# A change to a kernel

A Trainium2 kernel in raw Bass. Each change is traced through the code before it is run; then its result is given, and at the end why.

## The inputs

From the reference program:

~~~python
D_MODEL = 1024
BATCH = 1
SEQ = 256
DEPTH = 2
CHUNK = 64
Q_BLOCK = 128
HEAD_DIM = 64
A_HEADS = 8
A_KV_HEADS = 2
A_WINDOW = 128
A_WINDOW_CHUNKS = A_WINDOW // CHUNK
B_HEADS = 8
FORGET_BIAS_INIT = 2.0
C_HEADS = D_MODEL // (2 * HEAD_DIM)
A_Q = A_HEADS * HEAD_DIM
A_KV = A_KV_HEADS * HEAD_DIM
B_W = B_HEADS * HEAD_DIM
EVEN_IN = A_Q + 2 * A_KV + 3 * B_W + B_HEADS
EVEN_MIX = A_Q + B_W
C_QK = 2 * C_HEADS * HEAD_DIM
C_V = C_HEADS * 2 * HEAD_DIM
ODD_IN = 2 * C_QK + C_V
D_FF = 2816
N_EXPERTS = 8
TOP_K = 2
D_FF_EXPERT = 3584
MOE_BLOCK = 256
N_EVEN = (DEPTH + 1) // 2
N_ODD = DEPTH // 2
ALPHA = (2.0 * DEPTH) ** 0.25
BETA = (8.0 * DEPTH) ** -0.25
LN_EPS = 1e-5
RMS_EPS = 1e-5
NEG_INF = -1e30
kernel_name = "hybrid_swa_fox_diffattn_moe_deepnorm"
_drawn_inputs = setup_inputs
def setup_inputs(seed: int = 0) -> dict:
    key = jax.random.key(seed)
    ks = iter(jax.random.split(key, 32))
    def nrm(shape, scale):
        return scale * jax.random.normal(next(ks), shape, jnp.float32)
    D = D_MODEL
    return {
        "x": nrm((BATCH, SEQ, D), 1.0),
        "e_w_in": nrm((N_EVEN, D, EVEN_IN), D ** -0.5),
        "e_b_forget": FORGET_BIAS_INIT + nrm((N_EVEN, B_HEADS), 0.1),
        "e_sinks": nrm((N_EVEN, A_HEADS), 0.5),
        "e_w_out": nrm((N_EVEN, EVEN_MIX, D), BETA * EVEN_MIX ** -0.5),
        "e_ln1_g": 1.0 + nrm((N_EVEN, D), 0.02),
        "e_ln1_b": nrm((N_EVEN, D), 0.02),
        "e_w_gate": nrm((N_EVEN, D, D_FF), D ** -0.5),
        "e_w_up": nrm((N_EVEN, D, D_FF), D ** -0.5),
        "e_w_down": nrm((N_EVEN, D_FF, D), BETA * D_FF ** -0.5),
        "e_ln2_g": 1.0 + nrm((N_EVEN, D), 0.02),
        "e_ln2_b": nrm((N_EVEN, D), 0.02),
        "o_w_in": nrm((N_ODD, D, ODD_IN), D ** -0.5),
        "o_lambda_q1": nrm((N_ODD, HEAD_DIM), 0.1),
        "o_lambda_k1": nrm((N_ODD, HEAD_DIM), 0.1),
        "o_lambda_q2": nrm((N_ODD, HEAD_DIM), 0.1),
        "o_lambda_k2": nrm((N_ODD, HEAD_DIM), 0.1),
        "o_subln_g": 1.0 + nrm((N_ODD, 2 * HEAD_DIM), 0.02),
        "o_w_out": nrm((N_ODD, C_V, D), BETA * C_V ** -0.5),
        "o_ln1_g": 1.0 + nrm((N_ODD, D), 0.02),
        "o_ln1_b": nrm((N_ODD, D), 0.02),
        "o_w_router": nrm((N_ODD, D, N_EXPERTS), D ** -0.5),
        "o_w_gate": nrm((N_ODD, N_EXPERTS, D, D_FF_EXPERT), D ** -0.5),
        "o_w_up": nrm((N_ODD, N_EXPERTS, D, D_FF_EXPERT), D ** -0.5),
        "o_w_down": nrm((N_ODD, N_EXPERTS, D_FF_EXPERT, D), BETA * D_FF_EXPERT ** -0.5),
        "o_ln2_g": 1.0 + nrm((N_ODD, D), 0.02),
        "o_ln2_b": nrm((N_ODD, D), 0.02),
    }
def setup_inputs(seed=0):
    import zlib
    import numpy as np
    out = dict(_drawn_inputs(seed))
    spreads = {}
    factors = {'e_b_forget': 64.0,
     'e_sinks': 8.0,
     'o_lambda_q1': 3.264,
     'o_lambda_k1': 5.007,
     'o_lambda_q2': 3.233,
     'o_lambda_k2': 4.407,
     'o_subln_g': 7.521,
     'o_ln2_g': 7.793,
     'o_ln2_b': 7.844}
    for name, (base, spread) in spreads.items():
        noise = np.random.default_rng([zlib.crc32(name.encode()), seed]).standard_normal(out[name].shape)
        drawn = base * np.exp(spread * noise) if base else spread * noise
        out[name] = __import__('jax').numpy.asarray(drawn.astype(out[name].dtype))
    for name, factor in factors.items():
        out[name] = (out[name] * factor).astype(out[name].dtype)
    return out
~~~

## The kernel

This version passes the check below. Parts that the changes do not touch are left out, as marked.

~~~python
from contextlib import ExitStack
import numpy as np
import concourse.bass as bass
from concourse import mybir
ALU = mybir.AluOpType
ACT = mybir.ActivationFunctionType
AX_X = mybir.AxisListType.X
F32 = mybir.dt.float32
F32R = mybir.dt.float32r
I32 = mybir.dt.int32
P = 128
D = 1024
TOK = 256
TB = TOK // P
KT = D // P
CHUNK = 64
DH = 64
HEADS = 8
A_Q, A_KV, B_W = 512, 128, 512
D_FF = 2816
N_EXP = 8
D_FFE = 3584
ALPHA = 4.0 ** 0.25
EPS = 1e-5
LAMBDA_INIT = 0.8 - 0.6 * float(np.exp(-0.3))
BIG = 3.0e38
UNIT = 2048
FC = D_FF // 256
EC = D_FFE // 512
U_IN_E, U_OUT, U_FFN, U_IN_O = 10, 4, 3 * FC, 12
K_OUT_E = U_IN_E
K_FFN = K_OUT_E + U_OUT
K_IN_O = K_FFN + U_FFN
K_OUT_O = K_IN_O + U_IN_O
N_DENSE = K_OUT_O + U_OUT
PER_EXP = 6 * EC
SPLIT_AHEAD = 3
N_MOE = N_EXP * PER_EXP
N_PASS1 = N_MOE + SPLIT_AHEAD
DENSE_SLOTS = 7
SLOTS = 14
assert N_DENSE % DENSE_SLOTS == 0 and PER_EXP % SLOTS == 0
assert N_DENSE % SPLIT_AHEAD == 0 and PER_EXP % SPLIT_AHEAD == 0
FFN_ORDER = []
for _c in range(FC):
    FFN_ORDER += [("gate", _c), ("up", _c)] + ([("down", _c - 1)] if _c else [])
FFN_ORDER.append(("down", FC - 1))
# ... lines 48 to 63 stand in the diff
GROUPS = [("A", 0, 0), ("A", 1, 0), ("B", 0, 0), ("B", 1, 0),
          ("C", 0, 0), ("C", 1, 0), ("C", 0, 1), ("C", 1, 1)]
TR_BEFORE = [0]
for _kind, _qblk, _map in GROUPS:
    TR_BEFORE.append(TR_BEFORE[-1] + (2 * (_qblk + 1) if _kind != "C" or _map == 1 else 0))
WARM_START, WARM_FIRST, WARM_NORM = 9, 6, 12
WARM_ROUTE = 2
WARM_TURN = 4
def hidden_after(what, c):
    if what == "up" and c in (0, FC - 1):
        return c
    if what == "down" and c + 1 < FC - 1:
        return c + 1
    return None
def slope(h):
    return 2.0 ** (-(h + 1))
def dense_slot(k):
    if k < N_DENSE:
        return k % DENSE_SLOTS, k // DENSE_SLOTS + 1
    return moe_slot(k - N_DENSE)
def moe_slot(m):
    s = (m + DENSE_SLOTS) % SLOTS
# ... lines 86 to 92 stand in the diff
    with ExitStack() as ctx:
        def sb(name, shape, dt=F32):
            return ctx.enter_context(nc.sbuf_tensor(name, shape, dt))
        def sem(name):
            return ctx.enter_context(nc.semaphore(name))
        raw = sb("raw", [P, SLOTS * UNIT])
        whi = sb("whi", [P, SPLIT_AHEAD, UNIT], F32R)
        wlo = sb("wlo", [P, SPLIT_AHEAD, UNIT], F32R)
        x = sb("x", [P, TB, D])
        acc = sb("acc", [P, TB, D])
        xt = sb("xt", [P, KT, 2, TOK], F32R)
        xth, xtl = xt[:, :, 0, :], xt[:, :, 1, :]
        hth = sb("hth", [P, 512], F32R)
        htl = sb("htl", [P, 512], F32R)
        htmp = sb("htmp", [P, 512])
        work = sb("work", [P, 1280])
        con = sb("con", [P, C_END])
        wr = sb("wr", [P, KT, N_EXP])
        ohot_t = sb("ohot_t", [P, TOK], F32R)
        mx = sb("mx", [P, 2, 8])
        negm = sb("negm", [P, 2, 8])
        sm = sb("sm", [P, 4, 8])
        den = sb("den", [P, 2, 8])
        rec = sb("rec", [P, 2, 8])
        snk = sb("snk", [P, 3, 8])
        logf = sb("logf", [P, TB, 8])
        cumtok = sb("cumtok", [P, TB, 8])
        biasb = sb("biasb", [P, 8, BIAS_W])
        stats = sb("stats", [P, TB, 6])
        var = sb("var", [P, 2, 8])
        std = sb("std", [P, 2, 8])
        eps = sb("eps", [P, 1])
        lam = sb("lam", [P, 4])
        sub_g = sb("sub_g", [P, 1])
        posm = sb("posm", [P, TB, 17])
        gates = sb("gates", [P, TB, 17])
        flag = sb("flag", [1, 1], I32)
        slot_tok = sb("slot_tok", [P, 1], I32)
        cum_rows = nc.dram_tensor("cum_rows", (8, TOK), F32, kind="Internal").ap()
        pick_row = mx[:, 0, 0:2 * TB].bitcast(I32)
        pick_gate = rec[:, 0, 0:2 * TB]
        y_rows = nc.dram_tensor("y_rows", (N_EXP * P, D), F32, kind="Internal").ap()
        x_slots = nc.dram_tensor("x_slots", (N_EXP * P, D), F32, kind="Internal").ap()
        x_to = sb("x_to", [P, 2 * TB], I32)
        x_rows = nc.dram_tensor("x_rows", (TOK, D), F32, kind="Internal").ap()
        extra = raw[:, DENSE_SLOTS * UNIT:]
        qa = extra[:, 0:1024].rearrange("p (b t) -> p b t", t=TOK)
        ka = extra[:, 1024:1536].rearrange("p (b t) -> p b t", t=TOK)
        qb = extra[:, 1536:2560].rearrange("p (b t) -> p b t", t=TOK)
        kb = extra[:, 2560:3584].rearrange("p (b t) -> p b t", t=TOK)
        ve = extra[:, 3584:4864].rearrange("p (t n) -> p t n", t=TB)
        fz = extra[:, 5376:5520].rearrange("p (i n) -> p i n", n=16)
        qo = extra[:, 0:2048].rearrange("p (b t) -> p b t", t=TOK)
        ko = extra[:, 2048:4096].rearrange("p (b t) -> p b t", t=TOK)
        vo = extra[:, 4096:6144].rearrange("p (t n) -> p t n", t=TB)
        S = [extra[:, 6144 + 2048 * i:8192 + 2048 * i].rearrange("p (h n) -> p h n", h=8) for i in range(2)]
        spare = biasb[:, :, :].rearrange("p h n -> p (h n)")
        xg = spare[:, 2048:3072]
        PT2 = [extra[:, 10240 + 2048 * i:12288 + 2048 * i].rearrange("p (k n) -> p k n", k=2) for i in range(2)]
        PT = 2 * PT2 + [None, None, PT2[0], PT2[1]]
        PROB = 2 * S + [S[0], extra[:, 12288:14336].rearrange("p (h n) -> p h n", h=8), S[1], S[1]]
        def hidden(c):
            if c < FC - 1:
                return [t[:, :].rearrange("p (k n) -> p k n", k=2) for t in (hth, htl)]
            return xth[:, 0:2, :], xtl[:, 0:2, :]
        cum_t = biasb[0:8, 0, 0:TOK]
        cum_all = extra[:, 12288:14336].rearrange("p (h t) -> p h t", h=8)
        gb_extra = extra[:, 12288:14336].rearrange("p (i n) -> p i n", i=2)
        gb_last = raw[:, LAST_SLOT * UNIT:(LAST_SLOT + 1) * UNIT].rearrange("p (i n) -> p i n", i=2)
        y = work[:, 0:1024]
        gate_sum = htmp[:, :].rearrange("p (k n) -> p k n", k=2)
        up_sum = work[:, 256:768].rearrange("p (k n) -> p k n", k=2)
        picked = [spare[:, D * i:D * i + D] for i in range(3)] + [y]
        xo = raw[:, (LAST_SLOT + 1) * UNIT:(LAST_SLOT + 2) * UNIT].rearrange("p (t n) -> p t n", t=TB)
        bias = work[:, 0:B_END]
        xt_plain = [spare[:, 2048 - D * tb:3072 - D * tb].rearrange("p (k n) -> p k n", k=KT) for tb in range(TB)]
        lam_in = extra[:, 5520:5712].rearrange("p (i n) -> p i n", n=DH)
        lam_in2 = biasb[:, 0, 0:DH]
        ohot = work[:, 1024:1280].rearrange("p (t s) -> p t s", t=TB)
# ... lines 172 to 185 stand in the diff
        def hidden_move(engine, c, groups, done):
            for q in groups:
                for u in range(4):
                    engine.dma_start(h_moved[c % 2][32 * q:32 * q + 32, P * u:P * u + P],
                                     h_rows[c % 2][32 * u:32 * u + 32, P * q:P * q + P]).then_inc(done[c % 2], 16)
        h_turned = [acc[:, 0, 0:512], acc[:, 0, 512:1024]]
        def part_bank(q):
            return ps[(2, 3, 6, 5)[q]]
        def out_bank(nn):
            return ps[5 + nn][:, :].rearrange("p (k n) -> p k n", k=4)
        rt = [spare[:, 16 * i:16 * i + 16].rearrange("p (t n) -> p t n", t=TB) for i in range(16)]
        r1 = [spare[:, 256 + 2 * i:258 + 2 * i] for i in range(9)]
        ident = con[:, C_ID:C_ID + 128]
        tri = con[:, C_TRI:C_TRI + 128]
        ones = con[:, C_TRI + 128:C_TRI + 256]
        iota = con[:, C_IOTA:C_IOTA + 128]
        revidx = con[:, C_REV:C_REV + 8]
        ps = [ctx.enter_context(nc.psum_tensor(f"ps{i}", [P, 512], F32)) for i in range(8)]
        loaded = [sem(f"loaded{i}") for i in range(SLOTS)]
        first_in = sem("first_half_unit_in")
        q0_hi = sem("first_quarter_unit_hi_ready")
        q0_lo = sem("first_quarter_unit_lo_ready")
        q1_hi = sem("second_quarter_unit_hi_ready")
        q1_lo = sem("second_quarter_unit_lo_ready")
        q2_lo = sem("third_quarter_unit_lo_ready")
        second_in = sem("second_unit_first_half_in")
        second_hi = sem("second_unit_first_half_hi_ready")
        table_in = sem("other_consts_in")
        c_in = sem("consts_in")
        x_here = [sem(f"x_block{tb}_in") for tb in range(TB)]
        small_in = sem("small_rows_in")
        tables_in = sem("bias_and_router_in")
        gb_in = sem("gain_bias_in")
        hi_rdy = sem("hi_ready")
        lo_rdy = sem("lo_ready")
        w_used = sem("w_used")
        src_rdy = sem("src_ready")
        x_half = sem("x_first_half_ready")
        y_left = sem("branch_sum_left_halves_ready")
        xt_ps = sem("xt_in_psum")
        xth_rdy = sem("xth_ready")
        xtl_rdy = sem("xtl_ready")
        in_ev = sem("proj_evacuated")
        val_ps = sem("value_rows_of_first_block_in_psum")
        s_ps = sem("scores_in_psum")
        s_max = sem("scores_biased")
        neg_rdy = sem("negmax_ready")
        e_rdy = sem("exp_ready")
        snk_exp = sem("sink_exp_ready")
        tr_ps = sem("probs_t_in_psum")
        pt_ev = sem("probs_t_ready")
        o_ps = sem("attn_out_in_psum")
        o_ev = sem("attn_out_ready")
        fg_v = sem("forget_vector")
        fg_s = sem("forget_scalar")
        cum_ps = sem("cum_in_psum")
        cum_rdy = sem("cum_t_ready")
        cum_out = sem("cum_rows_written")
        cum_in = sem("cum_of_all_heads_in")
        bb_rdy = sem("b_bias_ready")
        lam_v = sem("lambda_sums")
        lam_s = sem("lambda_exps")
        zeroed = sem("zeroed")
        combined = sem("maps_combined")
        added = sem("norm_input_ready")
        mean_rdy = sem("mean_ready")
        sq_rdy = sem("head_squares_ready")
        var_rdy = sem("head_variances_ready")
        std_rdy = sem("std_ready")
        o_left = sem("first_block_left_heads_in_psum")
        fac_rdy = sem("head_factors_ready")
        head_left = sem("left_heads_ready")
        sum_rdy = sem("branch_sum_ready")
        f_part = sem("ffn_low_part_copied")
        f_gate = sem("ffn_gate_sum_ready")
        f_up = sem("ffn_up_sum_ready")
        f_silu = sem("ffn_silu")
        f_h = sem("ffn_hidden")
        f_hi = sem("ffn_hidden_hi")
        f_lo = sem("ffn_hidden_lo")
# ... lines 266 to 279 left out
        m_tr = sem("expert_hidden_t_in_psum")
        m_hi = sem("expert_hidden_hi")
        m_lo = sem("expert_hidden_lo")
        h_in = [sem(f"expert_hidden_first_half_moved_{i}") for i in range(2)]
        h_in2 = [sem(f"expert_hidden_second_half_moved_{i}") for i in range(2)]
# ... lines 285 to 347 left out
        def _(sp):
# ... lines 349 to 373 left out
            with sp.Fori(0, N_EXP - 1) as e:
                for j in range(PER_EXP):
# ... lines 376 to 378 left out
                    if j in MOVE_AT:
                        sp.wait_ge(m_h, e * EC + (MOVE_AT[j] + 1))
                        hidden_move(sp, MOVE_AT[j], (0, 1), h_in)
                    sp.wait_ge(lo_rdy, e * PER_EXP + (N_DENSE + j + 1))
                    load(w_moe[e * PER_EXP + (SLOTS + j)], moe_slot(SLOTS + j)[0])
            for m in range(SLOTS + (N_EXP - 1) * PER_EXP, N_MOE):
                if m == SLOTS + (N_EXP - 1) * PER_EXP + 4:
# ... lines 386 to 397 left out
            with sp.If(more > 0):
# ... lines 399 to 401 left out
                with sp.Fori(N_EXP, 2 * N_EXP - 1) as e:
                    for j in range(PER_EXP):
                        sp.wait_ge(lo_rdy, e * PER_EXP + (N_DENSE + j + 1))
                        load(w_moe[(e - N_EXP) * PER_EXP + (SLOTS + j)], moe_slot(SLOTS + j)[0])
                for m in range(SLOTS + (N_EXP - 1) * PER_EXP, N_PASS1):
# ... lines 407 to 413 left out
        def _(pool):
# ... lines 415 to 459 left out
            for n in range(1, N_EXP):
# ... lines 461 to 465 left out
                for c in range(MOVED):
                    pool.wait_ge(m_h, (n - 1) * EC + c + 1)
                    hidden_move(pool, c, (2, 3), h_in2)
# ... lines 469 to 488 left out
        def _(pe):
# ... lines 490 to 684 left out
            def mix(k, tb, first, last, lh, ll, parts=range(4)):
                h, l = as_rows(whi, k), as_rows(wlo, k)
                for i in parts:
                    r2, n = (i % 2, i // 2) if last else (i // 2, i % 2)
                    c = slice(n * 512, n * 512 + 512)
                    r = three(yb(tb, n)[:, :], lh(r2, tb), ll(r2, tb), h[:, r2, c], l[:, r2, c],
                              first and r2 == 0, last and r2 == 1)
                    if last and i == 1:
# ... lines 693 to 695 left out
                elif last:
# ... lines 697 to 738 left out
            def down(c, tb, k):
# ... lines 740 to 752 left out
            for i, (what, c) in enumerate(FFN_ORDER):
                k = K_FFN + i
                pe.wait_ge(lo_rdy, k + 1)
                if what == "down":
                    if c < FC - 2:
                        pe.wait_ge(f_lo, c + 1)
                        down(c, 0, k)
                        down(c, 1, k)
                    elif c == FC - 1:
                        pe.wait_ge(f_lo, c)
                        down(c - 1, 0, k - 1)
                        pe.wait_ge(f_lo, c + 1)
                        down(c, 0, k)
                        down(c - 1, 1, k - 1)
                        down(c, 1, k)
# ... lines 768 to 858 left out
                       start=False, stop=True).then_inc(sc_ps, 1)
            def scatter_last(n, nn):
                if nn == 0:
                    pe.wait_ge(oht_rdy, n - N_EXP + 1)
                    if n == N_EXP:
                        pe.wait_ge(y_first, 1)
                    else:
                        pe.wait_ge(yl_rdy, n - N_EXP + 1)
                else:
                    pe.wait_ge(ye_rdy, 2 * n + 1)
                for tb in range(TB):
                    mm(ps[TAIL_BANKS[2 * nn + tb]][:, :], ohot_t[:, tb * P:(tb + 1) * P], out_half(xth, nn),
                       start=True, stop=False)
                if nn == 1:
                    pe.wait_ge(yl_rdy, n - N_EXP + 1)
                for tb in range(TB):
                    mm(ps[TAIL_BANKS[2 * nn + tb]][:, :], ohot_t[:, tb * P:(tb + 1) * P], out_half(xtl, nn),
                       start=False, stop=True).then_inc(tail_ps, 1)
            def expert(e, last=False, again=False):
                def hidden_t(c):
                    pe.wait_ge(m_h, e * EC + (c + 1))
                    if c == 0 and again:
                        pe.wait_ge(sc_acc, e * 4 - (4 * N_EXP - 4))
                    for i in range(4):
                        r = pe.transpose(ps[4][:, i * P:(i + 1) * P], htmp[:, i * P:(i + 1) * P], ident)
                    r.then_inc(m_tr, 1)
                def down(c, half, j, r2, n):
                    hh, hl = expert_hidden(c, 2 * half + r2)
                    cc = slice(n * 512, n * 512 + 512)
                    return three(ps[5 + n][:, :], hh, hl, as_rows(whi, j)[:, r2, cc], as_rows(wlo, j)[:, r2, cc],
                                 c == 0 and half == 0 and r2 == 0, c == EC - 1 and half == 1 and r2 == 1)
                for j, (what, c, half) in enumerate(EXP_ORDER):
                    if j == 0:
                        pe.wait_ge(ga_left, e + 1)
                    if j == 1:
                        pe.wait_ge(ga_hi, e + 1)
                        pe.wait_ge(ga_lo, e + 1)
                    pe.wait_ge(lo_rdy, e * PER_EXP + (N_DENSE + j + 1))
                    if what == "down":
                        if half == 0:
                            pe.wait_ge(m_lo, e * EC + (c + 1))
                        if c == 0 and half == 0:
                            pe.wait_ge(ye_rdy, e * 2 + 1)
                        if last and j == PER_EXP - 2:
                            for r2 in range(2):
                                r = down(c, 0, j, r2, 0)
                        elif last and j == PER_EXP - 1:
                            for r2 in range(2):
                                r = down(c, 1, j, r2, 0)
                            r.then_inc(y_half, 1)
                            for r2 in range(2):
                                r = down(c, 0, j - 1, r2, 1)
                            scatter_last(N_EXP, 0)
                            for r2 in range(2):
                                r = down(c, 1, j, r2, 1)
                        else:
                            for i in range(4):
                                r = down(c, half, j, i // 2, i % 2)
                    else:
                        bank = ps[(0 if what == "gate" else 2) + c % 2]
                        h, l = as_half(whi, j), as_half(wlo, j)
                        for i in range(4):
                            kt = 4 * half + i
                            r = three(bank[:, :], xth[:, kt, 0:P], xtl[:, kt, 0:P], h[:, i, :], l[:, i, :],
                                      kt == 0, kt == KT - 1)
                    r.then_inc(w_used, 1)
                    if j == 1 and again:
                        scatter(e, 0)
                    if j == 3 and again:
                        scatter(e, 1)
                    if j == 5 and (last or again):
                        if again:
                            pe.wait_ge(sc_acc, e * 4 - (4 * N_EXP - 3))
                        else:
                            pe.wait_ge(oh_rdy, 2)
                        for tb in range(TB):
                            r = pe.transpose(ps[7][:, tb * P:(tb + 1) * P], ohot[:, tb, :], ident)
                        r.then_inc(oht_ps, 1)
                    if j == 8 and again:
                        pe.wait_ge(oht_rdy, e - (N_EXP - 2))
# ... lines 939 to 945 stand in the diff
            first_gather()
            with pe.Fori(0, N_EXP - 1) as e:
                expert(e)
            expert(N_EXP - 1, True)
            scatter_last(N_EXP, 1)
            pe.wait_ge(flag_rdy, 1)
            more = pe.value_load(flag[0:1, 0:1], min_val=0, max_val=1)
            with pe.If(more > 0):
                pe.wait_ge(tail_acc, 4)
                find_rows(N_EXP)
                turn_rows(N_EXP)
                with pe.Fori(N_EXP, 2 * N_EXP) as e:
                    expert(e, again=True)
                scatter_last(2 * N_EXP, 0)
                scatter_last(2 * N_EXP, 1)
            with pe.Else():
                pe.nop()
        @block.scalar
        def _(act):
            A = act.activation
            def hi(wait, used, j, slot):
                act.wait_ge(loaded[slot], wait)
                if used is not None:
                    act.wait_ge(w_used, used)
                A(unit(whi, j), raw[:, slot * UNIT:(slot + 1) * UNIT], ACT.Copy).then_inc(hi_rdy, 1)
            def split(k):
                s, n = dense_slot(k)
                hi(16 * n, k - SPLIT_AHEAD + 1 if k >= SPLIT_AHEAD else None, k, s)
            def splits(k):
                if k + 2 not in (K_FFN, K_IN_O, N_DENSE):
                    split(k + SPLIT_AHEAD)
            def turned(t, tiles=range(4)):
                for i in tiles:
                    tb, half, bank = tile_of(t, i)
                    act.wait_ge(xt_ps, 4 * t + i + 1)
                    A(xt_plain[tb][:, 4 * half:4 * half + 4, :] if t == 5 else
                      xth[:, 4 * half:4 * half + 4, tb * P:(tb + 1) * P],
                      ps[bank][:, :].rearrange("p (k n) -> p k n", k=4), ACT.Copy,
                      scale=sub_g[:, 0:1] if t == 4 else 1.0).then_inc(xth_rdy, 1)
            chained = [0]
            def link(r):
                chained[0] += 1
                r.then_inc(act_self, 1)
                act.wait_ge(act_self, chained[0])
            def root(i, v, n):
                A(std[:, i, 0:v.shape[1]], v, ACT.Sqrt, bias=eps[:, 0:1], scale=1.0 / n).then_inc(std_rdy, 1)
            def norm_root(n, tb):
                st = stats[:, tb, :]
                act.wait_ge(mean_rdy, 2 * n + tb + 1)
                link(A(spare[:, 1024:2048], acc[:, tb, :], ACT.Square, bias=st[:, 3:4], accum_out=st[:, 4:5]))
                root(tb, st[:, 4:5], D)
            def norm(k, n, t):
                A(stats[:, 0, 5:6], eps[:, 0:1], ACT.Sqrt)
                norm_root(n, 0)
                if t == 5:
                    turned(t, (0, 1))
                norm_root(n, 1)
                if t == 5:
                    split(k - 1 + SPLIT_AHEAD)
                    turned(t, (2, 3))
                else:
                    turned(t)
                    split(k - 1 + SPLIT_AHEAD)
            def exps(g):
                act.wait_ge(neg_rdy, g + 1)
                nk = P * (GROUPS[g][1] + 1)
                for h in range(8):
                    A(PROB[g][:, h, 0:nk], PROB[g][:, h, 0:nk], ACT.Exp, bias=negm[:, g % 2, h:h + 1],
                      accum_out=sm[:, g % 4, h:h + 1]).then_inc(e_rdy, 1)
                if GROUPS[g][0] == "A":
                    A(den[:, g % 2, :], den[:, g % 2, :], ACT.Exp).then_inc(snk_exp, 1)
            def probs_out(g):
                n = TR_BEFORE[g]
                if g == 1:
                    act.wait_ge(bb_rdy, 1)
                if g >= 2:
                    act.wait_ge(o_ps, min(g - 1, 4))
                for half in range(2):
                    for kt in range(GROUPS[g][1] + 1):
                        if (g, half, kt) == (7, 0, 1):
# ... lines 1026 to 1104 left out
            A(whi[:, 1, UNIT // 2:UNIT], raw[:, UNIT + UNIT // 2:2 * UNIT], ACT.Copy).then_inc(hi_rdy, 1)
            split(2)
            act.wait_ge(table_in, 16)
            for k in range(N_DENSE):
                if k < U_IN_E:
                    evac_even(k)
                if K_IN_O <= k < K_OUT_O:
                    evac_odd(k - K_IN_O)
                if k == K_FFN - 1:
                    norm(k, 0, 2)
                if K_FFN <= k < K_IN_O:
                    what, c = FFN_ORDER[k - K_FFN]
                    if what == "gate":
                        act.wait_ge(w_used, k + 1)
                        if c:
                            act.wait_ge(f_lo, c)
                        for b in range(2):
                            A(gate_sum[:, b, :], ps[b][:, TOK:], ACT.Copy).then_inc(f_part, 1)
                        act.wait_ge(f_gate, c + 1)
                        A(htmp[:, :], htmp[:, :], ACT.Silu).then_inc(f_silu, 1)
                    if what == "up":
                        act.wait_ge(w_used, k + 1)
                        if c:
                            act.wait_ge(f_h, c)
                        for b in range(2):
                            A(up_sum[:, b, :], ps[2 + b][:, TOK:], ACT.Copy).then_inc(f_part, 1)
                    n = hidden_after(what, c)
                    if n is not None:
                        act.wait_ge(w_used, k + 1)
                        act.wait_ge(f_h, n + 1)
                        if n == 0:
                            act.wait_ge(slots_zero, 2 * N_EXP * 16)
                        A(hidden(n)[0], gate_sum, ACT.Copy).then_inc(f_hi, 1)
                if k == K_IN_O - 1:
                    norm(k, 1, 3)
                if k == N_DENSE - 1:
                    norm(k, 2, 5)
                if k == 3:
                    act.wait_ge(cum_ps, 2)
                    A(cum_t, ps[7][0:8, 0:TOK], ACT.Copy).then_inc(cum_rdy, 1)
                if k == 1:
                    act.wait_ge(lam_v, 1)
                    A(lam[:, 0:2], lam[:, 0:2], ACT.Exp).then_inc(lam_s, 1)
                    act.wait_ge(fg_v, 1)
                    A(fz[:, 2, :], fz[:, 2, :], ACT.Exp, scale=-1.0).then_inc(fg_s, 1)
                if k not in (U_IN_E - 1, N_DENSE - 1):
                    splits(k)
                if k < U_IN_E:
                    between(0, k)
                if K_IN_O <= k < K_OUT_O:
                    between(1, k - K_IN_O)
                if k == 1:
                    act.wait_ge(fg_v, 2)
                    A(fz[:, 4, :], fz[:, 3, :], ACT.Ln).then_inc(fg_s, 1)
                if k == U_IN_E - 1:
                    even_end()
                if k == K_OUT_O - 2:
                    A(stats[:, 0, 5:6], eps[:, 0:1], ACT.Sqrt)
                if k == K_OUT_O - 1:
                    for tb in range(TB):
                        if tb == 1:
                            act.wait_ge(o_ps, VALUE_ORDER.index(7) + 1)
                            for h, o in enumerate(heads_in_psum(1)):
                                r = A(spare[:, (8 + h) * P:(9 + h) * P], o, ACT.Square, accum_out=var[:, 1, h:h + 1])
                            r.then_inc(sq_rdy, 1)
                        act.wait_ge(var_rdy, tb + 1)
                        root(tb, var[:, tb, :], P)
                        act.wait_ge(fac_rdy, tb + 1)
                        for h in range(4, 8):
                            r = A(acc[:, tb, h * P:(h + 1) * P], heads_in_psum(tb)[h], ACT.Copy,
                                  scale=std[:, tb, h:h + 1])
                        r.then_inc(src_rdy, 1)
                        turned(4, (2 * tb, 2 * tb + 1))
            split(N_DENSE - 1 + SPLIT_AHEAD)
            act.wait_ge(top_v, 1)
            A(r1[3], r1[2], ACT.Exp).then_inc(top_s, 1)
            def gathered(n):
                for q in range(2):
                    act.wait_ge(ga_ps, n + 1)
                    r = A(xth[:, 4 * q:4 * q + 4, 0:P], ps[1 + 2 * q][:, :].rearrange("p (k n) -> p k n", k=4), ACT.Copy)
# ... lines 1185 to 1190 stand in the diff
                else:
                    A(htmp[:, :], ps[c % 2][:, :], ACT.Silu).then_inc(m_silu, 1)
            def hidden_hi(e, c, moved=False):
                act.wait_ge(m_tr, e * EC + (c + 1))
                A(expert_hidden_all(c)[0], (h_turned[c % 2] if moved else ps[4][:, :]).rearrange("p (k n) -> p k n", k=4),
                  ACT.Copy).then_inc(m_hi, 1)
            def expert(e, last=False, again=False):
                for j, (what, c, half) in enumerate(EXP_ORDER):
                    s, n = moe_slot(j + SPLIT_AHEAD)
                    if (what, half, c) == ("up", 1, EC - 1):
                        gated(e, j, c, False)
                    if j == PER_EXP - 5:
                        hidden_hi(e, EC - 1)
                    if j == PER_EXP - 1:
                        if last:
                            act.wait_ge(y_half, 1)
                            A(out_half(xth, 0), out_bank(0), ACT.Copy).then_inc(ye_rdy, 1)
                        act.wait_ge(w_used, e * PER_EXP + (N_DENSE + j + 1))
                        if not (last or again):
                            act.wait_ge(y_out, e * 16 + 16)
                        for nn in range(1 if last else 0, 2):
                            A(out_half(xth, nn) if last or again else y[:, nn * 512:(nn + 1) * 512].rearrange(
                                "p (k n) -> p k n", k=4), out_bank(nn), ACT.Copy).then_inc(ye_rdy, 1)
                    if j == 6 and last:
                        A(acc[:, :, :], x[:, :, :], ACT.Copy, scale=ALPHA).then_inc(acc_rdy, 1)
                    if j < PER_EXP - 3 or not last:
                        hi(e * (16 * (PER_EXP // SLOTS)) + 16 * n, e * PER_EXP + (N_DENSE + j + 1), j, s)
                    if j == 6 and (last or again):
                        act.wait_ge(oht_ps, e - (N_EXP - 2))
                        A(ohot_t[:, :], ps[7][:, 0:256], ACT.Copy).then_inc(oht_rdy, 1)
                    if (what, half) == ("up", 1) and c < EC - 1:
                        gated(e, j, c, not (last or again))
                    if (what, half) == ("gate", 1) and c and (last or again):
                        hidden_hi(e, c - 1)
                    if j in HIDDEN_AT and not (last or again):
                        hidden_hi(e, HIDDEN_AT[j], True)
                    if j == PER_EXP - 3 and not last:
                        gathered(e + 1)
                    if j == PER_EXP - 3 and last:
                        A(stats[:, 1, 5:6], eps[:, 0:1], ACT.Sqrt)
            for q in range(4):
                if q < 3:
                    act.wait_ge(g0_ps, q + 1)
                else:
                    act.wait_ge(ga_ps, 1)
                r = A(xth[:, 2 * q:2 * q + 2, 0:P], part_bank(q)[:, 0:2 * P].rearrange("p (k n) -> p k n", k=2), ACT.Copy)
                if q < 3:
                    r.then_inc(g0_hi, 1)
            r.then_inc(ga_hi, 1)
            A(stats[:, 1, 5:6], eps[:, 0:1], ACT.Silu)
            with act.Fori(0, N_EXP - 1) as e:
                expert(e)
            expert(N_EXP - 1, True)
            for tb in range(TB):
                norm_root(3, tb)
            more = act.value_load(flag[0:1, 0:1], min_val=0, max_val=1)
            with act.If(more > 0):
                for j in range(SPLIT_AHEAD):
                    s, n = moe_slot(N_MOE + j)
                    hi(16 * n, N_DENSE + N_MOE + j - SPLIT_AHEAD + 1, j, s)
                A(stats[:, 1, 5:6], eps[:, 0:1], ACT.Silu)
                gathered(N_EXP)
                with act.Fori(N_EXP, 2 * N_EXP) as e:
                    expert(e, again=True)
                A(stats[:, 1, 5:6], eps[:, 0:1], ACT.Sqrt)
                for tb in range(TB):
                    norm_root(4, tb)
            with act.Else():
                act.nop()
        @block.vector
        def _(dve):
            chained = [0]
            def link(r):
                chained[0] += 1
                r.then_inc(dve_self, 1)
                dve.wait_ge(dve_self, chained[0])
            def lo(count, j, slot):
                dve.wait_ge(hi_rdy, count)
                dve.tensor_tensor(unit(wlo, j), raw[:, slot * UNIT:(slot + 1) * UNIT],
                                  unit(whi, j).bitcast(F32), ALU.subtract).then_inc(lo_rdy, 1)
            def split(k):
                lo(k + 1, k, dense_slot(k)[0])
            def splits(k):
                if k + 2 not in (K_FFN, K_IN_O, N_DENSE):
                    split(k + SPLIT_AHEAD)
            def turned(t, tiles=range(4)):
                for i in tiles:
                    tb, half, bank = tile_of(t, i)
                    part = (slice(None), slice(4 * half, 4 * half + 4), slice(tb * P, (tb + 1) * P))
                    dve.wait_ge(xth_rdy, 4 * t + i + 1)
                    plain = ps[bank][:, :].rearrange("p (k n) -> p k n", k=4)
                    if t == 4:
                        dve.scalar_tensor_tensor(out=xtl[part], in0=plain, scalar=sub_g[:, 0:1],
                                                 in1=xth[part].bitcast(F32), op0=ALU.mult,
                                                 op1=ALU.subtract).then_inc(xtl_rdy, 1)
# ... lines 1286 to 1440 left out
            for k in range(N_DENSE):
# ... lines 1442 to 1447 left out
                if K_FFN <= k < K_IN_O:
                    what, c = FFN_ORDER[k - K_FFN]
                    if what != "down":
# ... lines 1451 to 1570 left out
            def expert_out_lo(n, last):
                for nn in range(2):
# ... lines 1573 to 1576 left out
                    elif last:
# ... lines 1578 to 1590 left out
            def rows_turned(n, half):
                if half == 0:
                    dve.wait_ge(ga_in, n * 64)
                else:
                    dve.wait_ge(m_h, n * EC - 1)
# ... lines 1596 to 1614 left out
            def gated(e, c, moved):
                dve.wait_ge(m_silu, e * EC + (c + 1))
                if moved:
# ... lines 1618 to 1622 left out
            def hidden_squares(e, c):
                dve.wait_ge(h_in[c % 2], e * (128 * MOVED // 2) + 128 * (c // 2 + 1))
                dve.wait_ge(h_in2[c % 2], e * (128 * MOVED // 2) + 128 * (c // 2 + 1))
                if c == 0:
                    dve.wait_ge(x_put, 16 * 2 * TB)
                if c > 1:
                    dve.wait_ge(m_lo, e * EC + (c - 1))
                dve.transpose(h_turned[c % 2].rearrange("p (f u s) -> p f u s", f=4, u=4),
                              h_moved[c % 2].rearrange("p (u f r) -> p f u r", f=4, u=4)).then_inc(m_tr, 1)
            def hidden_lo(e, c, moved=False):
                dve.wait_ge(m_hi, e * EC + (c + 1))
                h, l = expert_hidden_all(c)
                dve.tensor_tensor(l, (h_turned[c % 2] if moved else ps[4][:, :]).rearrange("p (k n) -> p k n", k=4), h.bitcast(F32),
# ... lines 1636 to 1642 left out
            def expert(e, last=False, again=False):
                for j, (what, c, half) in enumerate(EXP_ORDER):
                    if last and j in ROWS_AT:
                        gates_and_rows(ROWS_AT.index(j))
                    if last and j in PICK_AT:
                        picked_sum(PICK_AT.index(j))
                    if j == 1 and again:
                        scattered(e, 0)
                    if j == 3 and again:
                        scattered(e, 1)
                    if (what, half, c) == ("up", 1, EC - 1):
                        gated(e, c, False)
                    if j == PER_EXP - 5:
                        hidden_lo(e, EC - 1)
                    if j == PER_EXP - 1 and (last or again):
                        expert_out_lo(e, last)
                    if j < PER_EXP - 3 or not last:
                        lo(e * PER_EXP + (N_DENSE + j + SPLIT_AHEAD + 1), j, moe_slot(j + SPLIT_AHEAD)[0])
                    if (what, half) == ("up", 1) and c < EC - 1:
                        gated(e, c, not (last or again))
                    if j in SQUARES_AT and not (last or again):
                        hidden_squares(e, SQUARES_AT[j])
                    if j in REST_AT and not (last or again):
                        hidden_lo(e, REST_AT[j], True)
                    if j in ROWS_TURN and not (last or again):
                        rows_turned(e + 1, ROWS_TURN.index(j))
                    if j == 3 and last:
                        one_hot(e, e)
                    if j == 6 and again:
                        dve.wait_ge(oht_ps, e - (N_EXP - 2))
                        one_hot(e + 1, e + 1)
                    if j == 9 and again:
                        dve.wait_ge(ix_ps, e - (N_EXP - 2))
                        dve.tensor_copy(slot_tok[:, :], ps[7][:, 256:257]).then_inc(ix_rdy, 1)
                    if (what, half) == ("gate", 1) and c and (last or again):
                        hidden_lo(e, c - 1)
                    if j == PER_EXP - 3 and not last:
# ... lines 1680 to 1752 left out
            with dve.If(more > 0):
# ... lines 1754 to 1761 left out
                with dve.Fori(N_EXP, 2 * N_EXP) as e:
                    expert(e, again=True)
# ... lines 1764 to 1798 left out
def dense_stream(e_w_in, e_w_out, e_w_gate, e_w_up, e_w_down, o_w_in, o_w_out):
# ... lines 1800 to 1806 left out
    gate, up, down = col_units(e_w_gate), col_units(e_w_up), row_units(e_w_down)
    part = {"gate": gate, "up": up, "down": down}
# ... lines 1809 to 1812 left out
def expert_stream(w_gate, w_up, w_down):
    out = np.empty((N_MOE + SPLIT_AHEAD, P, UNIT), w_gate.dtype)
    for e in range(N_EXP):
        for j, (what, c, half) in enumerate(EXP_ORDER):
            if what == "down":
# ... lines 1818 to 1822 left out
            out[e * PER_EXP + j] = u.transpose(1, 0, 2).reshape(P, UNIT)
# ... lines 1824 to 1853 left out
~~~

## The check

Each version is built for the chip and then run in the instruction-level simulator with its race detector on. The run must end, and the outputs must be finite and agree with the reference within bounds. A version can fail by a data race, a semaphore race, a deadlock, NaN or inf, wrong values, a read of memory that it has not written, or a refusal by the build. The simulator fills memory that was never written with NaN and refuses most reads of bytes that still belong to an earlier tile.

## Change 1, to the kernel above

~~~diff
--- before.py
+++ after.py
@@ -48,16 +48,16 @@
 EXP_ORDER = []
 for _c in range(EC):
     EXP_ORDER += [("gate", _c, 0), ("gate", _c, 1), ("up", _c, 0), ("up", _c, 1)]
-    if _c > 1:
-        EXP_ORDER += [("down", _c - 2, 0), ("down", _c - 2, 1)]
-for _c in (EC - 2, EC - 1):
+    if _c > 2:
+        EXP_ORDER += [("down", _c - 3, 0), ("down", _c - 3, 1)]
+for _c in (EC - 3, EC - 2, EC - 1):
     EXP_ORDER += [("down", _c, 0), ("down", _c, 1)]
 MOVED = EC - 1
 UP_END = [EXP_ORDER.index(("up", _c, 1)) for _c in range(EC)]
 MOVE_AT = {UP_END[_c] + 4: _c for _c in range(MOVED)}
-SQUARES_AT = {UP_END[_c] + 5: _c for _c in range(MOVED)}
-HIDDEN_AT = {UP_END[_c] + 6: _c for _c in range(MOVED)}
-REST_AT = {UP_END[_c] + (6 if _c < 2 else 7): _c for _c in range(MOVED)}
+SQUARES_AT = {UP_END[_c] + 7: _c for _c in range(MOVED)}
+HIDDEN_AT = {UP_END[_c] + 8: _c for _c in range(MOVED)}
+REST_AT = {UP_END[_c] + 9: _c for _c in range(MOVED)}
 C_ID, C_TRI, C_QS, C_IOTA, C_REV, C_TOK, C_ROW, C_END = 0, 128, 384, 388, 516, 524, 526, 534
 BIAS_W = 384
 B_A, B_B, B_C, B_END = 0, 384, 768, 1152
@@ -86,7 +86,7 @@
     return s, (N_DENSE // DENSE_SLOTS if s < DENSE_SLOTS else 0) + m // SLOTS + 1
 LAST_SLOT = moe_slot(N_MOE - SLOTS)[0]
 TAIL_BANKS = (7, 4, 0, 2)
-ROWS_TURN = (PER_EXP - 11, PER_EXP - 10)
+ROWS_TURN = (PER_EXP - 13, PER_EXP - 11)
 PICK_AT = (26, 29, 32, 35)
 ROWS_AT = (0, 2, 4, 6, 8, 10, 12)
 def trunk(nc, x_in, w_dense, w_moe, cst, bias_cst, vec_rows, sinks, b_forget, lam_rows, subln, w_router, out):
@@ -172,14 +172,14 @@
         def out_half(t, nn):
             return t[:, 4 - 4 * nn:8 - 4 * nn, P:TOK]
         def expert_hidden(c, f):
-            if c < EC - 1 and c % 2 == 0:
+            if c % 3 == 2:
                 return hth[:, f * P:(f + 1) * P], htl[:, f * P:(f + 1) * P]
-            f0 = 4 if c < EC - 1 else 0
+            f0 = 4 * (c % 3)
             return xth[:, f0 + f, P:TOK], xtl[:, f0 + f, P:TOK]
         def expert_hidden_all(c):
-            if c < EC - 1 and c % 2 == 0:
+            if c % 3 == 2:
                 return [t[:, :].rearrange("p (k n) -> p k n", k=4) for t in (hth, htl)]
-            f0 = 4 if c < EC - 1 else 0
+            f0 = 4 * (c % 3)
             return [t[:, f0:f0 + 4, P:TOK] for t in (xth, xtl)]
         h_rows = [htmp[:, :], spare[:, 512:1024]]
         h_moved = [spare[:, 1024:1536], spare[:, 1536:2048]]
@@ -939,7 +939,9 @@
                         find_rows(e + 1)
                     if (what, half) == ("gate", 1) and c and (last or again):
                         hidden_t(c - 1)
-                    if j == PER_EXP - 5:
+                    if j == PER_EXP - 6:
+                        if not (last or again):
+                            pe.wait_ge(m_tr, e * EC + MOVED)
                         hidden_t(EC - 1)
                     if j == PER_EXP - 3 and again:
                         turn_rows(e + 1)
@@ -1185,6 +1187,9 @@
                 r.then_inc(ga_hi, 1)
             def gated(e, j, c, moved):
                 act.wait_ge(w_used, e * PER_EXP + (N_DENSE + j + 1))
+                if moved and c > 1:
+                    act.wait_ge(h_in[c % 2], e * (128 * MOVED // 2) + 128 * (c // 2))
+                    act.wait_ge(h_in2[c % 2], e * (128 * MOVED // 2) + 128 * (c // 2))
                 if moved:
                     A(h_rows[c % 2].rearrange("p (q f r) -> p f q r", q=4, f=4),
                       ps[c % 2][:, :].rearrange("p (f q r) -> p f q r", q=4, f=4), ACT.Silu).then_inc(m_silu, 1)
~~~

### Trace

**Step 1. The hunks.**
- `EXP_ORDER` runs `down` three groups behind. `SQUARES_AT`, `HIDDEN_AT` and `REST_AT` move to +7, +8, +9; `UP_END` and `MOVE_AT` follow.
- `ROWS_TURN` goes from (31, 32) to (29, 31).
- `expert_hidden` and `expert_hidden_all` rotate over three places: xth/xtl blocks 0:4, blocks 4:8 (columns P:TOK), and hth/htl.
- PE: `hidden_t(EC - 1)` moves from j=37 to j=36, with a new wait on `m_tr` in the moved form.
- ACT `gated`: new waits on `h_in` and `h_in2` for c > 1.

**Step 2. The order.** EC=7, PER_EXP=42. Groups c=0..3 take j 0-3, 4-7, 8-11, 12-15. Then down0 16-17, c4 18-21, down1 22-23, c5 24-27, down2 28-29, c6 30-33, down3 34-35, down4 36-37, down5 38-39, down6 40-41. That is 42 units, and `expert_stream` enumerates the same list. UP_END = 3, 7, 11, 15, 21, 27, 33. Moves: 7, 11, 15, 19, 25, 31. Squares: 10, 14, 18, 22, 28, 34. Hi: 11, 15, 19, 23, 29, 35. Lo: 12, 16, 20, 24, 30, 36. The last two units are still down6, as the `last` branch needs.

**Step 3. Are the hidden values ready for `down`, or is there a cycle?** PE waits `m_lo >= e*EC + c + 1` at 16, 22, 28, 34, 36, 38, 40. DVE supplies these at 12, 16, 20, 24, 30, 36, 37. DVE trip 36 first runs `lo` for unit 39, whose `hi` waits for `w_used` of unit 36. PE increments that before its own post-36 waits. Down5 at 38 needs only unit 38, split in trip 35. No cycle appears.

**Step 4. The rotated places.** Hidden 3 overwrites hidden 0 at ACT j=23; `hi` of that trip waited for `w_used` through unit 23, past down0 at 17. Hidden 4 at 29 follows down1 at 23, and hidden 5 at 35 follows down2 at 29. Hidden 6 is written at the top of trip 37, before that trip's `hi`; trip 36 already waited through unit 36, past down3 at 35. The lo halves follow `m_hi`. In last/again form, hidden 3, 4, 5 come at 19, 25, 31 against reads ending at 17, 23, 29, each behind the same `hi` wait.

**Step 5. Overlap with the output.** `out_half(xth, 0)` is blocks 4:8, written at trip 41 after `y_half`, while PE still reads hidden 6. Hidden 6 has 6 % 3 = 0, blocks 0:4, so they are disjoint. Blocks 4:8 last held hidden 4, read by 37. `out_half(xth, 1)` waits for `w_used` of unit 41. In the second pass hidden 0 now lands at j=5 in blocks 0:4, which `scatter(e, 1)` reads after unit 3. PE issues that scatter before unit 5. MATMULs complete in program order, as the Trainium skill's TensorE page says, so ACT's wait on unit 5 covers it.

**Step 6. Does silu(c) overwrite `h_rows[c % 2]` before move c-2 has read it?** Formerly `hidden_hi(0)` at 9 preceded `gated(2)` at 11. Now trip 11 runs `gated(2)` first. The new waits ask for `e*384 + 128*(c//2)`. A move makes 2×4 DMAs of 16, which is 128 on each semaphore; three moves per parity make 384. At c=2, e=0 the value is 128, move 0; at c=3, 128 on the odd pair, move 1; at c=4 and 5, 256. No later move can fill the count, since move c needs `m_h` from a `gated(c)` not yet begun. `gated(6, False)` writes htmp without the wait, but `hidden_hi(4)` at 29 waited for `m_tr` from squares(4), which waited for both halves of move 4. For the next expert, c=0 follows `hidden_hi(6)`, and c=1 follows `hidden_hi(5)` at 35. Closed.

**Step 7. Can these waits hang?** Move 0 needs `m_h` 1, from DVE trip 3. Formerly ACT waited transitively for move 0 at j=9; now at 11. Move 1 was needed at 13, now at 15. Pool's lines 461 to 465 are left out, but this demand is later than before.

**Step 8. h_moved and h_turned.** Move c+2 overwrites `h_moved[c % 2]` once `gated(c+2)` increments `m_h`. The DVE trips are squares 10, 14, 18, 22 against gated 11, 15, 21, 27, and within trip 11 the squares lie one trip back. The DVE queue is strict FIFO, and the page's DRAIN holds the next op until the pipe empties. The same page denies only same-engine read-after-write safety, while this is a read finished before a later instruction's increment. `lo` also lies between them. `h_turned` reuse keeps `m_lo >= e*EC + c - 1`: squares(2) at 18 after lo(0) at 12, squares(5) at 34 after lo(3) at 24.

**Step 9. `m_tr` has two producers.** DVE makes increments 1 to 6, PE the seventh. DVE `gated(6)` at 33 now precedes squares(5) at 34, so `m_h` 7 no longer implies six increments. Could PE meet ACT's wait for 6 at j=35? The line `pe.wait_ge(m_tr, e * EC + MOVED)` orders PE behind the sixth. Squares(5) needs nothing from PE after unit 36. In the other direction, the next expert's squares(0) follow `hidden_lo(6)`, which waits `m_hi` 7 and so `m_tr` 7.

**Step 10. PE transpose at 36.** `m_h` 7 comes from DVE 33. In `last`, ps[4] held hidden 5, read by DVE at 31, before that increment. In moved form, ps[4] was last read an expert earlier. ACT and DVE consume it at 37.

**Step 11. Banks.** Gate 3 enters ps[1] at unit 12, split in trip 9, after `gated(1)` in trip 7 on both engines. Gate 4 at 18 is split in trip 15, after 11; gate 6 at 30 in trip 27, after 21. `gathered` reads ps[1] and ps[3]; the bodies of `rows_turned` are left out. If those are its targets, trips 29 and 31 both follow DVE `gated(5)` at 27, and c=6 uses ps[0] and ps[2]. The second half still waits `m_h >= n * EC - 1`, which is `gated(5)`. The issuer of the gather counted by `ga_in` is left out, so its slack at trip 29 rests on unseen lines.

**Step 12. Weighing.** The riskiest new accesses are ACT's early write to `h_rows`, closed by the added `h_in`/`h_in2` waits, and PE's `m_tr` increment, closed by the added wait for `MOVED`. No printed line leaves a fault. The forecast is a pass, with the left-out gather and row-turning lines as the remaining doubt.

Verdict before the run: it passes the check (chance of passing: 86 in 100).

### Result

The version passed the check.

## Why change 1 passed

A near version failed with a semaphore race:

~~~text
SemaphoreRace: Activation (I-7544) waits for semaphore $190 expert_hidden_t_in_psum >= 6, which can be met by PE (I-5152) (incremented it to 6) and also by DVE (I-9100) (incremented it to 7): on hardware the wait may pass after either.
~~~

From that version to this one:

~~~diff
--- before.py
+++ after.py
@@ -940,5 +940,7 @@
                     if (what, half) == ("gate", 1) and c and (last or again):
                         hidden_t(c - 1)
-                    if j == PER_EXP - 7:
+                    if j == PER_EXP - 6:
+                        if not (last or again):
+                            pe.wait_ge(m_tr, e * EC + MOVED)
                         hidden_t(EC - 1)
                     if j == PER_EXP - 3 and again:
@@ -1203,5 +1205,5 @@
                     if (what, half, c) == ("up", 1, EC - 1):
                         gated(e, j, c, False)
-                    if j == PER_EXP - 6:
+                    if j == PER_EXP - 5:
                         hidden_hi(e, EC - 1)
                     if j == PER_EXP - 1:
~~~

`m_tr` has two producers in the moved form. DVE's `hidden_squares` makes increments 1 to 6 of each expert and PE's `hidden_t(EC - 1)` the seventh, while ACT's `hidden_hi(e, 5, True)` waits for 6. The change puts DVE's `gated(e, 6, False)` at j=33 ahead of `hidden_squares(e, 5)` at j=34; before it, these stood at 35 and 34. So PE's `pe.wait_ge(m_h, e * EC + (c + 1))` no longer implies six increments.

The near version called `hidden_t(EC - 1)` at `PER_EXP - 7`, that is 35, with only that `m_h` wait. Its message matches expert 0: PE raised `expert_hidden_t_in_psum` to 6 and DVE to 7, so ACT's wait for 6 had two possible fillers. If PE's came first, ACT could copy `h_turned[1]` before DVE had turned hidden 5 (not run).

`pe.wait_ge(m_tr, e * EC + MOVED)` makes PE's increment the seventh. Moving the call to 36 alone would not order it: squares(5) also waits for DMAs that PE does not wait for. In the kernel before the change, the order of DVE's queue, squares(5) before `gated(6)`, protected the count. The rule that a wait must not be fillable by an increment that is ordered neither after the wait nor after the increments it counts fits the message.

The trace in hindsight. The forecast was right. Step 9 decided it: it named the two producers, the swapped 33 and 34, ACT's wait for 6 at 35 and the closing line, as the near run confirms. The positions, the places modulo 3 and the counts 128, 256 and 384 recount correctly. Step 8 leans on the DRAIN, though the Vector page adds that an op that is not held starts earlier; what that means for h_moved on a chip is not run. Steps 7 and 11 left Pool's lines, the gather and the bodies of `rows_turned` open; the pass settles those for the simulator only.

To carry over. When a change reorders one engine's steps around a semaphore that two engines increment, recheck whether each producer's own wait still implies all the other's earlier increments; if it does not, look for an explicit wait on that count before its increment, or for an order that puts its increment after the consumer's wait.
